# A change to a kernel

A Trainium2 kernel in raw Bass. Each change is traced through the code before it is run; then its result is given, and at the end why.

## The inputs

From the reference program:

~~~python
D_MODEL = 1024
BATCH = 1
SEQ = 128
DEPTH = 2
DEC_BATCH = 1
DEC_SEQ = 512
PAST_LEN = 128
GRID_W = 64
NORM_EPS = 1e-6
D_FF = 4 * D_MODEL
N_EVEN = (DEPTH + 1) // 2
N_ODD = DEPTH // 2
HEAD_DIM = 64
A_HEADS = 8
A_KV_HEADS = 2
A_WIDTH = A_HEADS * HEAD_DIM
A_KV_WIDTH = A_KV_HEADS * HEAD_DIM
Q_BLOCK = 128
ROPE_THETA = 10000.0
ATTN_SCALE = HEAD_DIM ** -0.5
B_HEADS = 8
B_DK = 64
B_DV = 64
B_FDIM = B_HEADS * B_DK
B_VDIM = B_HEADS * B_DV
B_CHUNK = 64
AB_SIZES = (A_WIDTH, A_KV_WIDTH, A_KV_WIDTH, B_FDIM, B_FDIM, B_FDIM, B_VDIM, B_VDIM)
AB_IN = A_WIDTH + 2 * A_KV_WIDTH + 3 * B_FDIM + 2 * B_VDIM
AB_OUT = A_WIDTH + B_VDIM
C_N = 64
C_HEADS = D_MODEL // C_N
DECAY_LORA = 64
AAA_LORA = 64
GATE_LORA = 128
LN_X_EPS = 64e-5
kernel_name = 'hybrid_dit_gqa_hgrn2_rwkv7_step'
~~~

The reference program's inputs, by name, type and shape:

~~~text
x_prompt: float32 [1, 128, 1024]
x_sample: float32 [1, 512, 1024]
cache_attn_k: float32 [1, 1, 128, 2, 64]
cache_attn_v: float32 [1, 1, 128, 2, 64]
state_hgrn_fwd: float32 [1, 1, 8, 64, 64]
state_hgrn_bwd: float32 [1, 1, 8, 64, 64]
state_rwkv_fwd: float32 [1, 1, 16, 64, 64]
state_rwkv_bwd: float32 [1, 1, 16, 64, 64]
c: float32 [1, 1024]
c_ctx: float32 [1024]
ada_w: float32 [2, 1024, 6144]
ada_b: float32 [2, 6144]
norm1_w: float32 [2, 1024]
norm2_w: float32 [2, 1024]
ab_w_in: float32 [1, 1024, 3328]
ab_w_out: float32 [1, 1024, 1024]
attn_q_norm: float32 [1, 64]
attn_k_norm: float32 [1, 64]
hgrn_lb: float32 [2, 512]
hgrn_g_norm: float32 [1, 64]
rwkv_mix: float32 [1, 6, 1024]
rwkv_wr: float32 [1, 1024, 1024]
rwkv_wk: float32 [1, 1024, 1024]
rwkv_wv: float32 [1, 1024, 1024]
rwkv_wo: float32 [1, 1024, 1024]
rwkv_w0: float32 [1, 2, 1024]
rwkv_w1: float32 [1, 2, 1024, 64]
rwkv_w2: float32 [1, 2, 64, 1024]
rwkv_a0: float32 [1, 2, 1024]
rwkv_a1: float32 [1, 2, 1024, 64]
rwkv_a2: float32 [1, 2, 64, 1024]
rwkv_g1: float32 [1, 1024, 128]
rwkv_g2: float32 [1, 128, 1024]
rwkv_k_k: float32 [1, 1024]
rwkv_k_a: float32 [1, 1024]
rwkv_r_k: float32 [1, 16, 64]
rwkv_ln_w: float32 [1, 1024]
rwkv_ln_b: float32 [1, 1024]
mlp_w1: float32 [2, 1024, 4096]
mlp_w2: float32 [2, 4096, 1024]
~~~

## The kernel

This version passes the check below. Parts that the changes do not touch are left out, as marked.

~~~python
from contextlib import ExitStack
import numpy as np
import concourse.bass as bass
from concourse import mybir
F32 = mybir.dt.float32
F32R = mybir.dt.float32r
ALU = mybir.AluOpType
ACT = mybir.ActivationFunctionType
AXX = mybir.AxisListType.X
P = 128
D = 1024
KT = D // P
NS, NP_ = 512, 128
# ... lines 14 to 28 left out
def constants():
# ... lines 30 to 40 left out
    up, down = np.where(i < 64, s < t, s > t), np.where(i < 64, s > t, s < t)
    for b in range(4):
        c[:, C_DIAG + 64 * b:C_DIAG + 64 * b + 64] = near & (up if b < 2 else down)
    c[:, C_OFF:C_OFF + 64] = ~near & up
# ... lines 45 to 72 left out
HGROUPS = 4
WB = 2048
HN = T // 2
M_NH = 8 * T
M_NL = M_NH + KT * T
M_HH = M_NL + KT * T
M_HL = M_HH + 4 * 7 * HN
M_SUM = M_HL + 4 * 8 * HN
M_W0 = M_HH + KT * 1024
M_RAW = RING - 2 * WB
M_WH = RING
M_WL = M_WH + 2 * WB
def program(nc, a, o):
    with ExitStack() as ctx:
# ... lines 87 to 95 left out
        SCW = sb("silu_c_rows", [P, KT, 32])[:, :, :]
# ... lines 97 to 101 left out
        PS = ctx.enter_context(nc.psum_tensor("psum", [P, 8, 512], F32))
        sems = {}
        def S(name):
            if name not in sems:
                sems[name] = ctx.enter_context(nc.semaphore(name))
            return sems[name]
# ... lines 108 to 123 left out
        def mm(out, lhsT, rhs, start=True, stop=True, shared=False):
            return nc.tensor.matmul(out, lhsT, rhs, start=start, stop=stop, skip_group_check=shared)
# ... lines 126 to 132 left out
        V, A, G = nc.vector, nc.scalar, nc.gpsimd
# ... lines 134 to 191 left out
        def load_blocks(sp, name, after=lambda i: None, skip=0):
            for i, (w, kt, n, _) in enumerate(stages[name]):
                if i < skip:
                    continue
# ... lines 196 to 217 left out
        def products(pe, name, act, each=None, after=lambda n: None):
            n = first_tile[name]
            for i, (_, kt, cn, tiles) in enumerate(stages[name]):
# ... lines 221 to 223 left out
                for kind, j, _x in tiles:
# ... lines 225 to 227 left out
                    for k in range(kt):
# ... lines 229 to 231 left out
                        if n in fast_of:
                            wh, wl, xh, xl, x0 = fast_operands(name, n)
# ... lines 234 to 237 left out
                            mm(PS[:, pb, 0:NS], wh[:, k, :], xh(k), start=k == 0, stop=False)
                            mm(PS[:, pb, 0:NS], wh[:, k, :], xl(k), start=False, stop=False)
                            mm(PS[:, pb, 0:NS], wl[:, k, :], xh(k), start=False, stop=k == kt - 1)
                            last = mm(PS[:, pb + 1, 0:NP_], w[:, k, 128 * j:128 * j + 128], act(i, k)[:, NS:T], **se)
                        elif kind == "cm":
                            lw = w[:, k, 128 * j:128 * j + 128]
                            mm(PS[:, pb, 0:NS], lw, act(i, k)[:, 0:NS], **se)
                            last = mm(PS[:, pb + 1, 0:NP_], lw, act(i, k)[:, NS:T], **se)
                        elif kind == "tm":
                            last = mm(PS[:, pb, 0:cn], act(i, k)[:, 128 * _x:128 * _x + 128], w[:, k, :], **se)
                        else:
                            last = mm(PS[:, pb, 0:128], act(i, k)[:, 128 * _x:128 * _x + 128], w[:, k, 128:256], **se)
                    last.then_inc(S("tile_product"), 1)
                    after(n)
                    n += 1
        def tile_list(name):
            n = first_tile[name]
            for i, (_, kt, cn, tiles) in enumerate(stages[name]):
# ... lines 256 to 260 left out
        for name in FAST:
            fast_first[name] = len(fast_n)
            for n, i, (kind, _j, _x) in tile_list(name):
                if kind == "cm" and stages[name][i][2] > 128:
                    fast_of[n] = len(fast_n)
                    fast_n.append((n, i, _j))
        def rounded(name, offset, k, n):
            return in_arena(name, offset, [P, k, n], F32R)[:, :, :]
        def pieces(name, offsets):
            return [rounded(f"{name}_w{q}", off, KT, P) for q, off in enumerate(offsets)]
# ... lines 271 to 274 left out
        OUT_H, OUT_L = ([[rounded(f"mixed{l}_{x}{k}", at + NS * k, 1, NS)[:, 0, :] for k in range(KT)] for l, at in enumerate(ats)]
                        for x, ats in (("high", (24 * T, 24 * T + 4096)), ("low", (24 * T + 4096, 40 * T))))
# ... lines 277 to 302 left out
        def fast_high(act, f):
            name, n, b, raw = fast_raw(f)
# ... lines 305 to 307 left out
            A.activation(fast_operands(name, n)[0], raw, ACT.Copy).then_inc(S("fast_high"), 1)
        def fast_low(dve, f):
            name, n, _b, raw = fast_raw(f)
            w = fast_operands(name, n)
            dve.wait_ge(S("fast_high"), f + 1)
            V.tensor_tensor(w[1], raw, w[0], ALU.subtract).then_inc(S("fast_low"), 1)
# ... lines 314 to 322 left out
        def ada_rows_pe(pe, l, b):
            i = first_block["ada1"] + LATE.index((l, b)) if late(l, b) else first_block["ada0"] + b
# ... lines 325 to 328 left out
            elif b >= 2:
                pe.wait_ge(S("ada_cols"), b - 1)
            for k in range(KT):
                st = 32 * (k % 4)
                last = mm(PS[st:st + 32, ada_bank(l, b), :], SCW[:, k, :], w[:, k, :], start=k < 4, stop=k >= 4)
            last.then_inc(S("tile_product"), 1)
# ... lines 335 to 340 left out
        def ada_act(act, l, b):
            act.wait_ge(S("tile_product"), (first_tile["ada1"] + LATE.index((l, b)) if late(l, b) else first_tile["ada0"] + b) + 1)
            if b >= 2:
                act.wait_ge(S("ada_turned"), 12 * l + b - 1)
            A.activation(AROWS[late(l, b)][:, b % 2, :], PS[:, ada_bank(l, b), :], ACT.Copy).then_inc(S("ada_rows"), 1)
# ... lines 346 to 358 left out
        def ada_dve(dve, step, l, b0, b1):
            ADA = ADAS[:, l, :, :]
            dve.wait_ge(S("ada_cols"), 12 * l + b1)
            m = slice(4 * b0, 4 * b1)
# ... lines 363 to 365 left out
            for w, (row, q) in enumerate(((R_N1, 8), (R_N2, 32))):
                if not 4 * b0 <= q < 4 * b1:
                    continue
# ... lines 369 to 374 left out
        def norm_square(act, i, k, ready, count):
            act.wait_ge(S(ready), count)
            if k >= 2:
                act.wait_ge(S("norm_squares_added"), 6 * i + max(1, k - 2))
            A.activation(unit(NORM_AT[i][k % 2]), unit(U_X + k), ACT.Square).then_inc(S("norm_square"), 1)
        def norm_pool(pool, i):
            a0, a1, total = (unit(u) for u in NORM_AT[i])
            for k in range(1, KT - 1):
                pool.wait_ge(S("norm_square"), 8 * i + k + 1)
# ... lines 384 to 392 left out
        def norm_act(act, step, i, w):
            H = unit(U_H, 8)
            sh = 0 if w == 0 else 24
            for k in range(KT):
# ... lines 397 to 399 left out
                for g, (t0, n) in enumerate(GROUPS):
# ... lines 401 to 406 left out
        def norm_pe(pe, i):
            pe.wait_ge(S("norm_squares_added"), 6 * i + 6)
            for x, last in ((unit(NORM_AT[i][2]), False), (unit(NORM_AT[i][1]), True)):
                if last:
                    pe.wait_ge(S("norm_square"), 8 * i + 8)
                mm(PS[:, 4, 0:NS], con(C_MEAN), x[:, 0:NS], start=not last, stop=last)
                ins = mm(PS[:, 5, 0:NP_], con(C_MEAN), x[:, NS:T], start=not last, stop=last)
# ... lines 414 to 436 left out
            if i == 1 and k == 0:
                for q in range(2):
                    dve.wait_ge(S(f"hgrn_final_out{q}"), 2 * 32)
            split(dve, "norm_high", "norm_split", NTMP[:, k % 2, :], NH[:, k, :], NL[:, k, :])
        NH = in_arena("norm_high", M_NH, [P, KT, T], F32R)[:, :, :]
        NL = in_arena("norm_low", M_NL, [P, KT, T], F32R)[:, :, :]
        NTMP = in_arena("norm_whole", M_HH, [P, 2, T])[:, :, :]
        HBH = in_arena("hidden_high", M_HH, [P, 4, 7, HN], F32R)[:, :, :, :]
        HRAW = in_arena("hidden", M_HL, [P, 4, 8, HN])[:, :, :, :]
        HBL = in_arena("hidden_low", M_HL, [P, 4, 8, HN], F32R)[:, :, :, :]
        WRAW = in_arena("weights", M_RAW, [P, 2, WB])[:, :, :]
        WHI = in_arena("weights_high", M_WH, [P, 2, WB], F32R)[:, :, :]
        WLO = in_arena("weights_low", M_WL, [P, 2, WB], F32R)[:, :, :]
        SUMS = in_arena("weight_sums", M_SUM, [P, 4, 4, P])[:, :, :, :]
        W0H, W0L = (in_arena(f"first_{x}", M_W0 + 1024 * q, [P, KT, P], F32R)[:, :, :] for q, x in enumerate(("high", "low")))
        def block_of(w, kt):
# ... lines 453 to 459 stand in the diff
        W_A11, W_S1, W_S2, W_A12, W_S3, W_S4, W_A22 = range(7)
# ... lines 461 to 480 stand in the diff
            return WRAW[:, g % 2, :].rearrange("p (k r n) -> p r k n", k=4, r=4)
        def split(dve, high_sem, low_sem, x, high, low):
            split_n[high_sem] = split_n.get(high_sem, 0) + 1
            V.tensor_copy(high, x).then_inc(S(high_sem), 1)
            dve.wait_ge(S(high_sem), split_n[high_sem])
            V.tensor_tensor(low, x, high, ALU.subtract).then_inc(S(low_sem), 1)
        def mlp_sp(sp, l):
            for n, (grp, kind, b) in enumerate(BLOCKS):
                g = NBLK * l + n
                if n >= 2:
                    before, what, i = BLOCKS[n - 2]
# ... lines 492 to 498 stand in the diff
                else:
                    src = a["mlp_w2"][l][1024 * grp:1024 * grp + 1024, 256 * b:256 * b + 256]
                sp.dma_start(WRAW[:, g % 2, :].rearrange("p (k n) -> p k n", k=KT), src.rearrange("(k p) n -> p k n", p=P))\
                    .then_inc(S(f"mlp_loaded{g % 2}"), 16)
# ... lines 503 to 512 stand in the diff
                        if j == 0:
# ... lines 514 to 520 stand in the diff
                                         start=k == 0 and term == 0, stop=k == KT - 1 and term == 2)
                        if k == KT - 1:
                            ins.then_inc(S("up_product"), 1)
                    return
                pe.wait_ge(S("mlp_weights_low"), UPS * l + 4 * grp + b + 1)
                for j in range(2):
                    t = 8 * grp + 2 * b + j
# ... lines 528 to 544 stand in the diff
                        pe.wait_ge(S("slot_low"), prepared_n(l, grp, i, slot_))
                        if q in (6, 7, 4):
                            pe.wait_ge(S("down_evacuated"), done_n(l, grp, i, {6: 1, 7: 6, 4: 7}[q]))
                        elif q == 3 and i:
# ... lines 549 to 558 stand in the diff
                        for term, (w, x) in enumerate(((wh, xh), (wh, xl), (wl, xh))):
                            ins = mm(PS[:, bank, 0:HN], w[:, k, :], x, start=k == 0 and term == 0 and (q in (1, 5, 2) or bank == 3),
# ... lines 561 to 568 stand in the diff
            if b >= 2:
# ... lines 570 to 580 stand in the diff
                return SUMS[:, S_OF[j], :, :]
            return quarters(NBLK * l + 8 * grp + 4 + i)[:, R_OF[j]]
        def slot_high(act, l, grp, i, j):
            wait_loaded(act, NBLK * l + 8 * grp + 4 + i)
            if i:
# ... lines 586 to 606 stand in the diff
                dve.wait_ge(S("weight_sums"), n + part)
                V.tensor_tensor(SUMS[:, 1 + part], SUMS[:, part], w[:, (0, 2)[part - 1]], ALU.add).then_inc(S("weight_sums"), 1)
        def mlp_first_block(dve, l):
            g = NBLK * l
            wait_loaded(dve, g)
            raw = block_of(WRAW[:, g % 2, :], KT)[:, :, 0:P]
            V.tensor_copy(W0H, raw).then_inc(S("first_high"), 1)
            dve.wait_ge(S("first_high"), l + 1)
# ... lines 615 to 625 stand in the diff
            def hidden(grp, b, j):
                t = 8 * grp + 2 * b + j
                act.wait_ge(S("up_product"), TILES * l + t + 1)
                h = HRAW[:, b, 2 * j:2 * j + 2, :]
                A.activation(h, PS[:, 2 * j:2 * j + 2, 0:HN], ACT.Relu).then_inc(S("up_evacuated"), 1)
                act.wait_ge(S("up_evacuated"), TILES * l + t + 1)
                A.activation(h, h, ACT.Square).then_inc(S("hidden_raw"), 1)
                act.wait_ge(S("hidden_raw"), TILES * l + t + 1)
                if j == 0:
# ... lines 635 to 690 stand in the diff
                for g, t0, t1 in ((0, 0, HN),) if half == 0 else ((0, HN, NS), (1, NS, T)):
                    x, c = X[:, m, t0:t1], t0 - HN * half
                    ins = V.scalar_tensor_tensor(x, PS[:, bank, c:c + t1 - t0], gate[:, m, g:g + 1], x, ALU.mult, ALU.add)
                return ins
            def evacuate(grp, i, q):
                n = done_n(l, grp, i, q)
                dve.wait_ge(S("down_product"), n)
                if n > 1:
                    dve.wait_ge(S("down_evacuated"), n - 1)
                bank = bank_of(i, q)
                if i == 0 and q == 5:
# ... lines 702 to 731 stand in the diff
            for k in range(KT):
                dve.wait_ge(S("norm_out"), k + 1)
                step(V.tensor_copy(IN_T[:, k % 2, :], H[:, k, 0:NS]))
                V.tensor_tensor(IN_L[:, k, :], H[:, k, 0:NS], IN_T[:, k % 2, :], ALU.subtract).then_inc(S("in_split"), 1)
            f0 = fast_first["in"]
            fast_low(dve, f0)
            dve.wait_ge(S("in_split"), KT)
            dve.wait_ge(S("tile_product"), fast_n[f0][0])
            for k in range(KT):
                V.tensor_copy(IN_H[:, k, 0:NS], H[:, k, 0:NS]).then_inc(S("fast_x"), 1)
            n0 = first_tile["in"]
            fast_low(dve, f0 + 1)
            for n in range(n0 + 11, n0 + 31):
                i, x = n - n0, tile_at("in", n)[2]
                if i < 30:
                    fast_low(dve, fast_of[n + 1])
                if 11 <= i < 16:
# ... lines 749 to 755 left out
                elif i >= 23:
# ... lines 757 to 760 left out
        def residual_dve(dve, name, gate):
# ... lines 762 to 765 left out
            for k in range(KT):
                dve.wait_ge(S("out_high"), KT * int(name[-1]) + k + 1)
                V.tensor_tensor(OUT_L[int(name[-1])][k], out_x(name, k), OUT_H[int(name[-1])][k], ALU.subtract).then_inc(S("fast_x"), 1)
            fast_low(dve, f0 + 1)
            for n, _, (_, j, m) in tile_list(name):
                dve.wait_ge(S("tile_product"), n + 1)
                pb = 2 * (n % 2)
                for g, (t0, c) in enumerate(GROUPS):
# ... lines 774 to 778 left out
                elif fast_of[n] + 2 == f0 + 8:
                    mlp_first_block(dve, int(name[-1]))
        def out_splits_act(act, step, name):
            f0 = fast_first[name]
            fast_high(act, f0)
            for k in range(KT):
                A.activation(OUT_H[int(name[-1])][k], out_x(name, k), ACT.Copy).then_inc(S("out_high"), 1)
            fast_high(act, f0 + 1)
            i = 1 + 2 * int(name[-1])
            for k in range(KT):
                if k < 6:
                    fast_high(act, f0 + 2 + k)
                norm_square(act, i, k, "tile_evacuated", first_tile[name] + k + 1)
            norm_rms(act, step, i)
        def evac_act(act, name, func, tm_dst, after=lambda n: None, gated=lambda x: False):
            first_gated = first_tile["in"] + 23
            for n, i, (kind, j, x) in tile_list(name):
                act.wait_ge(S("tile_product"), n + 1)
                pb = 2 * (n % 2)
                if gated(x) and kind == "cm":
# ... lines 799 to 803 left out
                    continue
                if kind == "cm":
                    ins = A.activation(unit(x), pair(pb), func(x))
                else:
                    dst, c = tm_dst(kind, j, x)
                    ins = A.activation(dst, PS[:, pb, 0:c], ACT.Copy)
# ... lines 810 to 823 left out
        def qk_act(act, step, n):
# ... lines 825 to 841 left out
            if i == 17:
                act.wait_ge(S("key_psum"), 1)
                A.activation(KOUT, PS[:, 7, 0:128], ACT.Copy).then_inc(S("key_out"), 1)
                act.wait_ge(S("qk_roped"), 1)
                K = unit(U_K)
                for kv in range(2):
                    r0 = 64 * kv
                    for half in range(2):
                        h = slice(64 * half, 64 * half + 64)
                        A.activation(KD[h, kv, 0:NS], K[r0:r0 + 64, 0:NS], ACT.Copy)
                        A.activation(KD[h, kv, NS:T], PS[r0:r0 + 64, 7, 128:256], ACT.Copy)
                        A.activation(KD[h, kv, T:768], K[r0:r0 + 64, NS:T], ACT.Copy)
# ... lines 854 to 893 left out
        HALF = [slice(0, 64), slice(64, 128)]
# ... lines 895 to 898 left out
        def attn_pe(pe):
            def scores(m):
# ... lines 901 to 903 left out
                for c0, n, b in ((0, NS, 0), (NS, NP_, 1)) if t < 4 else ((T, NP_, 0),):
                    for h, r in enumerate(HALF):
# ... lines 906 to 916 left out
            def values(m):
# ... lines 918 to 922 left out
                vc = slice(64 * (hp // 2), 64 * (hp // 2) + 64)
                for j in range(kt):
                    v = VA[:, 4, vc] if t == 4 else (VA[:, j, vc] if j < 4 else CK[:, 1, vc])
                    for h, r in enumerate(HALF):
# ... lines 927 to 967 left out
        def attn_act(act):
# ... lines 969 to 977 left out
            def probs_b(m):
                k = keys_of(ATT[m][1])
                act.wait_ge(S("att_inverse"), 2 * m + 2)
                A.activation(PR[m % 2][:, 1, 0:k], PR[m % 2][:, 1, 0:k], ACT.Copy, scale=att_small(m, 1)[:, 3:4])\
                    .then_inc(S("att_probs_b"), 1)
            def heads_out(m):
                hp, t = ATT[m]
                act.wait_ge(S("att_values"), m + 1)
                A.activation(unit(U_MIX + hp)[:, 128 * t:128 * t + 128], PS[:, 7, 0:128], ACT.Copy).then_inc(S("att_out"), 1)
# ... lines 987 to 1018 left out
        def hgrn_pe(pe):
            def scores(m):
# ... lines 1021 to 1024 left out
                for d in range(2):
                    t = tile_of(i, d)
                    for h in range(2):
                        r = slice(64 * h, 64 * h + 64)
# ... lines 1029 to 1040 left out
            def increments(m):
# ... lines 1042 to 1047 left out
                for d in range(2):
                    t = tile_of(i, d)
                    for x in range(2):
                        c = x if d == 0 else 1 - x
                        cr = slice(64 * c, 64 * c + 64)
                        for h in range(2):
                            r = slice(64 * h, 64 * h + 64)
# ... lines 1055 to 1057 left out
            def outputs(m):
# ... lines 1059 to 1064 left out
                for d in range(2):
                    t = tile_of(i, d)
                    for h, r in enumerate(HALF):
                        mm(PS[r, 3, 128 * d:128 * d + 128], VB[:, t, 128 * p + 64 * h:128 * p + 64 * h + 64],
                           HGM[:, m % 2, d, h, :], start=d == 0, stop=False, shared=True)
                for d in range(2):
                    t = tile_of(i, d)
                    for x in range(2):
                        c = x if d == 0 else 1 - x
                        for h, r in enumerate(HALF):
# ... lines 1075 to 1087 left out
            for m in range(NH_):
# ... lines 1089 to 1097 left out
                elif m + 1 < NH_:
# ... lines 1099 to 1106 left out
        def hgrn_dve(dve, step):
# ... lines 1108 to 1128 left out
            def mask(m):
# ... lines 1130 to 1132 left out
                for d in range(2):
                    ins = V.tensor_tensor(HGM[:, m % 2, d, :, :], PS[:, 0:2, 128 * d:128 * d + 128],
                                          con(C_HGRN + 128 * d).unsqueeze(1).broadcast_to([P, 2, 128]), ALU.mult)
                ins.then_inc(S("hgrn_masked"), 1)
            def states(m):
# ... lines 1138 to 1145 left out
                for x in range(2):
                    if 2 * i + x == 7:
                        continue
# ... lines 1149 to 1193 left out
        def hgrn_act(act, step):
# ... lines 1195 to 1205 left out
            def key_rows(m):
# ... lines 1207 to 1209 left out
                A.activation(HKT[:, m % 2, :, :].rearrange("p d c -> p (d c)"), PS[:, 2, 0:256], ACT.Copy).then_inc(S("hgrn_key_rows"), 1)
            def out(m):
# ... lines 1212 to 1215 left out
                for d in range(2):
                    t = tile_of(i, d)
                    A.activation(OD[:, d, 128 * t:128 * t + 128], PS[:, 3, 128 * d:128 * d + 128], ACT.Copy).then_inc(S("hgrn_out"), 1)
# ... lines 1219 to 1248 left out
        def hgrn_pool(pool):
# ... lines 1250 to 1253 left out
            for p in range(4):
# ... lines 1255 to 1257 left out
                for d in range(2):
                    ins = G.tensor_tensor(KE[p % 2][:, d, :].rearrange("p (c x) -> p c x", c=NCH),
                                          h_key(p, d).rearrange("p (c x) -> p c x", c=NCH),
                                          HDEC[:, p % 2, d, :].unsqueeze(2).broadcast_to([P, NCH, 64]), ALU.mult)
# ... lines 1262 to 1447 left out
        def rwkv_pe(pe):
            before = [None]
# ... lines 1450 to 1462 left out
            def side(item):
# ... lines 1464 to 1467 left out
                if kind in LORA:
# ... lines 1469 to 1472 left out
                    else:
                        lora("wa".index(kind), 0, 0, NS).then_inc(S("rwkv_lora"), 1)
# ... lines 1475 to 1562 left out
            def off_diagonal(m):
# ... lines 1564 to 1566 left out
                for hh, h, d in ALL8:
                    c0 = 128 * h + 64 * hh
                    last = mm(PS[HALF[d], 2, c0:c0 + 64], QO[m % 2][HALF[d], h, 0, hh, :], DD[HALF[d], h, 1, hh, :])
                    c0 = 128 * step_of(d, hh) + 64 * h
                    ins = mm(PS[HALF[d], 3, c0:c0 + 64], KB[m % 2][HALF[1 - d], h, d, hh, 0:64], UV[m % 2][HALF[1 - d], step_of(d, hh), 2 * d + h, :])
                last.then_inc(S("b_product"), 1)
# ... lines 1573 to 1637 left out
        def rwkv_act(act, step):
# ... lines 1639 to 1643 left out
            def side(item):
                kind, q = item
                if kind in LORA:
# ... lines 1647 to 1650 left out
                    act.wait_ge(S("rwkv_lora"), 3 * q + LORA.index(kind) + 1)
# ... lines 1652 to 1670 left out
                elif kind == "final":
# ... lines 1672 to 1674 left out
                    A.activation(STO, PS[:, 6, 0:128], ACT.Copy).then_inc(S("rwkv_final"), 1)
# ... lines 1676 to 1678 left out
                elif kind == "bonus":
                    act.wait_ge(S("rwkv_bonus_psum"), q + 1)
                    A.activation(BN[q % 2], pair(6), ACT.Copy, scale=64.0).then_inc(S("rwkv_bonus"), 1)
# ... lines 1682 to 1703 left out
            def squares(m):
                act.wait_ge(S("a_product"), 4 * m + A_PR["Q2"])
                A.activation(A1.rearrange("p d w h x -> p d (w h x)"), PS[:, 0:2, 0:256], ACT.Copy).then_inc(S("a_scalar"), 1)
            def fourths(m):
                act.wait_ge(S("a_product"), 4 * m + A_PR["Q4"])
                A.activation(A2.rearrange("p d w h x -> p d (w h x)"), PS[:, 0:2, 0:384], ACT.Copy).then_inc(S("a_scalar"), 1)
            def diagonal(m):
                act.wait_ge(S("b_product"), 8 * m + B_PR["D"])
                A.activation(DD.rearrange("p d w h x -> p d (w h x)"), PS[:, 2:4, 0:256], ACT.Copy).then_inc(S("b_scalar"), 1)
            def off_diagonal(m):
                act.wait_ge(S("b_product"), 8 * m + B_PR["N"])
                A.activation(NT.rearrange("p h w c x -> p (h w c x)"), PS[:, 2, 0:256], ACT.Copy).then_inc(S("b_scalar"), 1)
# ... lines 1716 to 1718 left out
                A.activation(XV[m % 2].rearrange("p s h v -> p (s h v)"), PS[:, 3, 0:256], ACT.Copy).then_inc(S("b_scalar"), 1)
            def turn_keys(m):
# ... lines 1721 to 1723 left out
                A.activation(BTs[m % 2].rearrange("p h d w x -> p h (d w x)"), PS[:, 6:8, 0:256], ACT.Copy).then_inc(S("b_scalar"), 1)
# ... lines 1725 to 1730 left out
            def walk_y(n, s):
# ... lines 1732 to 1734 left out
                for d in range(2):
                    t = tile_of(n % 5, d)
                    A.activation(YD[d][:, 128 * t:128 * t + 128], PS[:, 4 + d, 192:320], ACT.Copy).then_inc(S("rwkv_y"), 1)
# ... lines 1738 to 1749 left out
        def rwkv_dve(dve, step):
# ... lines 1751 to 1754 left out
            def cum(q, d):
# ... lines 1756 to 1759 left out
                V.tensor_tensor(SW[d], BC[d], SW[d], ALU.subtract).then_inc(S("rwkv_cum"), 1)
# ... lines 1761 to 1791 left out
            def gram(m):
                dve.wait_ge(S("a_product"), 4 * m + A_PR["Q"])
                V.tensor_tensor(QD.rearrange("p d w h x -> p d (w h x)"), PS[:, 0:2, 0:256],
                                con(C_DIAG, 256).unsqueeze(1).broadcast_to([P, 2, 256]), ALU.mult).then_inc(S("a_vector"), 1)
# ... lines 1796 to 1831 left out
            def side(item):
# ... lines 1833 to 1835 left out
                elif kind == "mean":
                    dve.wait_ge(S("rwkv_mean"), q + 1)
                    V.tensor_tensor(K[:, q, :], YS, pair(6), ALU.subtract).then_inc(S("rwkv_centred"), 1)
# ... lines 1839 to 1883 left out
        def rwkv_pool(pool, step):
# ... lines 1885 to 1887 left out
            def s2(n, s):
# ... lines 1889 to 1895 left out
                G.tensor_tensor(S2, st, dec.broadcast_to([P, 2, 64]), ALU.mult).then_inc(S("rwkv_s2"), 1)
# ... lines 1897 to 2008 left out
        def setup_act(act, step):
            for k in range(KT):
# ... lines 2011 to 2018 left out
                A.activation(unit(U_X + k), pair(2 * (k % 2)), ACT.Copy).then_inc(S("x_in"), 1)
# ... lines 2020 to 2022 left out
        def setup_dve(dve, step):
# ... lines 2024 to 2033 left out
            V.tensor_tensor(LB[:, 3, :], l1, LB[:, 4, :], ALU.subtract).then_inc(S("lb_max"), 1)
# ... lines 2035 to 2239 left out
~~~

## The check

Each version is built for the chip and then run in the instruction-level simulator with its race detector on. The run must end, and the outputs must be finite and agree with the reference within bounds. A version can fail by a data race, a semaphore race, a deadlock, NaN or inf, wrong values, a read of memory that it has not written, or a refusal by the build. The simulator fills memory that was never written with NaN and refuses most reads of bytes that still belong to an earlier tile.

## Change 1, to the kernel above

~~~diff
--- before.py
+++ after.py
@@ -453,7 +453,7 @@
             return w.rearrange("p (k n) -> p k n", k=kt)
         BLOCKS = [(grp, kind, b) for grp in range(HGROUPS) for kind in ("up", "down") for b in range(4)]
         NBLK = len(BLOCKS)
-        UPS, TILES, DOWNS = 4 * HGROUPS, 8 * HGROUPS, 4 * HGROUPS
+        UPS, TILES = 4 * HGROUPS, 8 * HGROUPS
         FIRST_STEPS = [(0, 0), (0, 1)] + [s for k in range(KT - 2) for s in ((1, k), (0, k + 2))] + [(1, KT - 2), (1, KT - 1)]
         split_n = {}
         H_B11, H_B12, H_B21, H_B22, H_T1, H_T3, H_T2, H_T4 = range(8)
@@ -461,20 +461,24 @@
         S_OF = {W_S3: 0, W_S1: 1, W_S2: 2, W_S4: 3}
         R_OF = {W_A11: 0, W_A12: 2, W_A22: 3}
         Q_OF = {1: (W_A11, H_B11), 5: (W_S1, H_T1), 6: (W_S2, H_T2), 2: (W_A12, H_B21), 7: (W_S3, H_T3), 3: (W_S4, H_B22), 4: (W_A22, H_T4)}
-        WALK = [[(1, 0, 3), (5, 0, 3), (2, 0, 3), (3, 0, 3), (1, 3, 4), (2, 3, 4), (6, 0, 4), (5, 3, 4), (7, 0, 4), (3, 3, 4), (4, 0, 4)]]
-        WALK += [[(q, 0, 4) for q in (1, 5, 6, 2, 7, 3, 4)]] * 3
-        DONE = [[q for q, _k0, k1 in walk if k1 == 4] for walk in WALK]
-        PREPARED = [[W_A11, W_S1, W_S2, W_A12, W_S4, W_S3, W_A22]] + [[Q_OF[q][0] for q in DONE[i]] for i in range(3)]
-        def down_n(l, grp, i):
-            return DOWNS * l + 4 * grp + i
+        WALK = [(0, q, 0, 3) for q in (1, 5, 2, 3)] + [(0, q, 3, 4) for q in (1, 2)]
+        WALK += [(0, 6, 0, 4), (0, 5, 3, 4), (0, 3, 3, 4), (0, 7, 0, 4), (1, 1, 0, 4), (0, 4, 0, 4)]
+        WALK += [(1, q, 0, 4) for q in (5, 6, 2, 7, 3, 4)] + [(i, q, 0, 4) for i in (2, 3) for q in (1, 5, 6, 2, 7, 3, 4)]
+        DONE = [(i, q) for i, q, _k0, k1 in WALK if k1 == 4]
+        PREPARED = [(0, j) for j in range(7)] + [(i + 1, Q_OF[q][0]) for i, q in DONE if i < 3]
+        SUMS_DONE = [max(n for n, (i, j) in enumerate(PREPARED) if i == d and j in S_OF) + 1 for d in range(4)]
+        def group_n(l, grp):
+            return HGROUPS * l + grp
         def done_n(l, grp, i, q):
-            return 7 * down_n(l, grp, i) + DONE[i].index(q) + 1
+            return 28 * group_n(l, grp) + DONE.index((i, q)) + 1
         def prepared_n(l, grp, i, j):
-            return 7 * down_n(l, grp, i) + PREPARED[i].index(j) + 1
+            return 28 * group_n(l, grp) + PREPARED.index((i, j)) + 1
         def bank_of(i, q):
             if i == 0 and q == 3:
                 return 3
             return 4 * (i % 2) + {1: 0, 6: 0, 7: 0, 4: 0, 5: 1, 3: 1, 2: 2}[q]
+        def tiles_of(x, g):
+            return x[:, g % 2, :].rearrange("p (j k n) -> p j k n", j=2, k=KT)
         def slots_of(x):
             return x.rearrange("p s (j k n) -> p (s j) k n", j=4, k=4)
         def quarters(g):
@@ -492,7 +496,7 @@
                     if what == "up":
                         sp.wait_ge(S("mlp_weights_low"), UPS * l + 4 * before + i + 1)
                     else:
-                        sp.wait_ge(S("slot_low"), 7 * down_n(l, before, i) + 7)
+                        sp.wait_ge(S("slot_low"), 28 * group_n(l, before) + max(x for x, (d, _j) in enumerate(PREPARED) if d == i) + 1)
                 if kind == "up":
                     c = 1024 * grp + 256 * b
                     src = a["mlp_w1"][l][:, c:c + 256]
@@ -503,10 +507,9 @@
         def wait_loaded(eng, g):
             eng.wait_ge(S(f"mlp_loaded{g % 2}"), 16 * (g // 2 + 1))
         def mlp_pe(pe, l):
-            hidden = 12 * HGROUPS * l
             def up(grp, b):
                 g = NBLK * l + 8 * grp + b
-                wh, wl = (block_of(x[:, g % 2, :], KT) for x in (WHI, WLO))
+                wh, wl = (tiles_of(x, g) for x in (WHI, WLO))
                 if grp == 0 and b == 0:
                     pe.wait_ge(S("first_low"), l + 1)
                     for j, k in FIRST_STEPS:
@@ -514,7 +517,7 @@
                             pe.wait_ge(S("norm_split"), KT * l + k + 1)
                         elif k == 0:
                             pe.wait_ge(S("mlp_weights_low"), UPS * l + 1)
-                        high, low = (wh[:, k, P:2 * P], wl[:, k, P:2 * P]) if j else (W0H[:, k, :], W0L[:, k, :])
+                        high, low = (wh[:, 1, k, :], wl[:, 1, k, :]) if j else (W0H[:, k, :], W0L[:, k, :])
                         for term, (w, x) in enumerate(((high, NH), (high, NL), (low, NH))):
                             for g2 in range(2):
                                 ins = mm(PS[:, 2 * j + g2, 0:HN], w, x[:, k, HN * g2:HN * g2 + HN],
@@ -528,17 +531,16 @@
                     if b:
                         pe.wait_ge(S("up_evacuated"), TILES * l + t - 1)
                     else:
-                        pe.wait_ge(S("down_evacuated"), 7 * down_n(l, grp - 1, 3))
-                    c = slice(128 * j, 128 * j + 128)
+                        pe.wait_ge(S("down_evacuated"), done_n(l, grp - 1, 2, 4))
                     for k in range(KT):
                         for term, (w, x) in enumerate(((wh, NH), (wh, NL), (wl, NH))):
                             for g2 in range(2):
-                                ins = mm(PS[:, 2 * j + g2, 0:HN], w[:, k, c], x[:, k, HN * g2:HN * g2 + HN],
+                                ins = mm(PS[:, 2 * j + g2, 0:HN], w[:, j, k, :], x[:, k, HN * g2:HN * g2 + HN],
                                          start=k == 0 and term == 0, stop=k == KT - 1 and term == 2)
                     ins.then_inc(S("up_product"), 1)
-            def down(grp, i):
-                h = hidden + 12 * grp
-                for q, k0, k1 in WALK[i]:
+            def down(grp):
+                h = 16 * group_n(l, grp)
+                for i, q, k0, k1 in WALK:
                     slot_, o = Q_OF[q]
                     bank = bank_of(i, q)
                     if k0 == 0:
@@ -549,10 +551,13 @@
                             pe.wait_ge(S("down_evacuated"), done_n(l, grp, i, 5))
                         elif i == 0:
                             pe.wait_ge(S("up_evacuated"), TILES * l + 8 * grp + (7 if q in (1, 5) else 8))
-                        elif down_n(l, grp, i) > 1:
-                            pe.wait_ge(S("down_evacuated"), 7 * (down_n(l, grp, i) - 1))
+                        elif i >= 2:
+                            pe.wait_ge(S("down_evacuated"), done_n(l, grp, i - 2, 4))
+                        elif group_n(l, grp):
+                            pe.wait_ge(S("down_evacuated"), 28 * group_n(l, grp))
                     if i == 0:
-                        pe.wait_ge(S("hidden_split"), h + (9 if k1 == 3 else 10 if o == H_B11 else 11 if o in (H_B21, H_B22) else 12))
+                        last = {H_B11: 1, H_B21: 2, H_B22: 2, H_T1: 3, H_T3: 3, H_T2: 4, H_T4: 4}[o]
+                        pe.wait_ge(S("hidden_split"), h + 12 + (last if k1 == 4 else 0))
                     wh, wl = (slots_of(x)[:, slot_] for x in (WHI, WLO))
                     for k in range(k0, k1):
                         xh, xl = HBH[:, k, o - (o > H_B12), :], HBL[:, k, o, :]
@@ -561,8 +566,12 @@
                                      stop=k == 3 and term == 2, shared=True)
                     if k1 == 4:
                         ins.then_inc(S("down_product"), 1)
-            for grp, kind, b in BLOCKS:
-                (up if kind == "up" else down)(grp, b)
+            for grp in range(HGROUPS):
+                for b in range(4):
+                    up(grp, b)
+                down(grp)
+        def raw_tiles(g):
+            return WRAW[:, g % 2, :].rearrange("p (k j n) -> p k j n", k=KT, j=2)
         def up_high(act, l, grp, b):
             g = NBLK * l + 8 * grp + b
             wait_loaded(act, g)
@@ -570,11 +579,12 @@
                 act.wait_ge(S("up_product"), TILES * l + 8 * grp + 2 * b - 2)
             elif grp:
                 act.wait_ge(S("down_product"), done_n(l, grp - 1, 3, (2, 4)[b]))
-            A.activation(WHI[:, g % 2, :], WRAW[:, g % 2, :], ACT.Copy).then_inc(S("mlp_weights_high"), 1)
+            A.activation(tiles_of(WHI, g).rearrange("p j k n -> p k j n"), raw_tiles(g), ACT.Copy).then_inc(S("mlp_weights_high"), 1)
         def up_low(dve, l, grp, b):
             g = NBLK * l + 8 * grp + b
             dve.wait_ge(S("mlp_weights_high"), UPS * l + 4 * grp + b + 1)
-            V.tensor_tensor(WLO[:, g % 2, :], WRAW[:, g % 2, :], WHI[:, g % 2, :], ALU.subtract)\
+            low, high = (tiles_of(x, g).rearrange("p j k n -> p k j n") for x in (WLO, WHI))
+            V.tensor_tensor(low, raw_tiles(g), high, ALU.subtract)\
                 .then_inc(S("mlp_weights_low"), 1)
         def slot_raw(l, grp, i, j):
             if j in S_OF:
@@ -586,21 +596,21 @@
                 q = next(q for q, (x, _o) in Q_OF.items() if x == j)
                 act.wait_ge(S("down_product"), done_n(l, grp, i - 1, q))
             else:
-                act.wait_ge(S("up_product"), TILES * l + 8 * grp + (6 if j < 4 else 8))
+                act.wait_ge(S("up_product"), TILES * l + 8 * grp + (6 if j < 4 else 7 if j < 6 else 8))
             if j in S_OF:
-                act.wait_ge(S("weight_sums"), 3 * down_n(l, grp, i) + {W_S3: 1, W_S1: 1, W_S2: 2, W_S4: 3}[j])
+                act.wait_ge(S("weight_sums"), 3 * (4 * group_n(l, grp) + i) + {W_S3: 1, W_S1: 1, W_S2: 2, W_S4: 3}[j])
             A.activation(slots_of(WHI)[:, j], slot_raw(l, grp, i, j), ACT.Copy).then_inc(S("slot_high"), 1)
         def slot_low(dve, l, grp, i, j):
             dve.wait_ge(S("slot_high"), prepared_n(l, grp, i, j))
             V.tensor_tensor(slots_of(WLO)[:, j], slot_raw(l, grp, i, j), slots_of(WHI)[:, j], ALU.subtract)\
                 .then_inc(S("slot_low"), 1)
         def weight_sums(dve, l, grp, i, part):
-            g, n = NBLK * l + 8 * grp + 4 + i, 3 * down_n(l, grp, i)
+            g, n = NBLK * l + 8 * grp + 4 + i, 3 * (4 * group_n(l, grp) + i)
             w = quarters(g)
             if part == 0:
                 wait_loaded(dve, g)
                 if n:
-                    dve.wait_ge(S("slot_low"), 7 * (n // 3 - 1) + max(PREPARED[i - 1].index(j) for j in S_OF) + 1)
+                    dve.wait_ge(S("slot_low"), 28 * group_n(l, grp - (i == 0)) + SUMS_DONE[i - 1])
                 V.tensor_tensor(SUMS[:, 0:2], w[:, 0:4:3], w[:, 1:2].broadcast_to([P, 2, 4, P]), ALU.add)\
                     .then_inc(S("weight_sums"), 1)
             else:
@@ -615,11 +625,11 @@
             V.tensor_tensor(W0L, raw, W0H, ALU.subtract).then_inc(S("first_low"), 1)
         def second_tile_high(act, l):
             g = NBLK * l
-            raw, high = (block_of(x[:, g % 2, :], KT)[:, :, P:2 * P] for x in (WRAW, WHI))
+            raw, high = raw_tiles(g)[:, :, 1, :], tiles_of(WHI, g)[:, 1]
             A.activation(high, raw, ACT.Copy).then_inc(S("mlp_weights_high"), 1)
         def second_tile_low(dve, l):
             g = NBLK * l
-            raw, high, low = (block_of(x[:, g % 2, :], KT)[:, :, P:2 * P] for x in (WRAW, WHI, WLO))
+            raw, high, low = raw_tiles(g)[:, :, 1, :], tiles_of(WHI, g)[:, 1], tiles_of(WLO, g)[:, 1]
             dve.wait_ge(S("mlp_weights_high"), UPS * l + 1)
             V.tensor_tensor(low, raw, high, ALU.subtract).then_inc(S("mlp_weights_low"), 1)
         def mlp_act(act, step, l):
@@ -635,56 +645,60 @@
                     A.activation(HBH[:, b, 0, :], HRAW[:, b, H_B11, :], ACT.Copy).then_inc(S("hidden_high"), 1)
                 else:
                     A.activation(HBH[:, b, 1:3, :], HRAW[:, b, H_B21:H_B22 + 1, :], ACT.Copy).then_inc(S("hidden_high"), 1)
-            def sums_high(grp, b):
-                act.wait_ge(S("hidden_sums"), UPS * l + 4 * grp + b + 1)
-                A.activation(HBH[:, b, 3:7, :], HRAW[:, b, H_T1:H_T4 + 1, :], ACT.Copy).then_inc(S("hidden_high"), 1)
-            for grp, kind, b in BLOCKS:
-                if kind == "up":
+            def sums_high(grp, b, part):
+                act.wait_ge(S("hidden_sums"), 2 * (4 * group_n(l, grp) + b) + part + 1)
+                A.activation(HBH[:, b, 3 + 2 * part:5 + 2 * part, :], HRAW[:, b, 4 + 2 * part:6 + 2 * part, :], ACT.Copy)\
+                    .then_inc(S("hidden_high"), 1)
+            for grp in range(HGROUPS):
+                for b in range(4):
                     if b < 3:
                         up_high(act, l, grp, b + 1)
                     else:
-                        for j in PREPARED[0][:4]:
+                        for j in range(4):
                             slot_high(act, l, grp, 0, j)
-                    for j in range(2):
-                        hidden(grp, b, j)
+                    hidden(grp, b, 0)
                     if b == 3:
+                        slot_high(act, l, grp, 0, W_S3)
                         slot_high(act, l, grp, 0, W_S4)
-                    sums_high(grp, b)
-                    if b == 3:
-                        for j in (W_S3, W_A22):
-                            slot_high(act, l, grp, 0, j)
-                else:
-                    if b < 3:
-                        for j in PREPARED[b + 1]:
-                            slot_high(act, l, grp, b + 1, j)
-                    elif grp + 1 < HGROUPS:
+                    hidden(grp, b, 1)
+                    for part in range(2):
+                        sums_high(grp, b, part)
+                slot_high(act, l, grp, 0, W_A22)
+                for i, q in DONE:
+                    if i < 3:
+                        slot_high(act, l, grp, i + 1, Q_OF[q][0])
+                    elif q == 2 and grp + 1 < HGROUPS:
                         up_high(act, l, grp + 1, 0)
-                    if l == 0 and grp + 1 == HGROUPS and b:
-                        for k in (2 * b - 2, 2 * b - 1):
-                            norm_square(act, 2, k, "down_evacuated", 7 * down_n(0, grp, b))
+                    if l == 0 and grp + 1 == HGROUPS and i and q == 5:
+                        for k in (2 * i - 2, 2 * i - 1):
+                            norm_square(act, 2, k, "down_evacuated", done_n(l, grp, i - 1, 4))
             if l == 0:
                 for k in (KT - 2, KT - 1):
-                    norm_square(act, 2, k, "down_evacuated", 7 * DOWNS)
+                    norm_square(act, 2, k, "down_evacuated", 28 * HGROUPS)
                 norm_rms(act, step, 2)
         def mlp_dve(dve, step, l):
             X = unit(U_X, 8)
             V.tensor_scalar(NGATE, ADAS[:, l, 40:48, :], -1.0, None, ALU.mult).then_inc(S("negative_gate"), 1)
             dve.wait_ge(S("negative_gate"), l + 1)
             def hidden(grp, b):
-                h, n = HRAW[:, b], UPS * l + 4 * grp + b
+                h, n = HRAW[:, b], 4 * group_n(l, grp) + b
                 dve.wait_ge(S("hidden_raw"), TILES * l + 8 * grp + 2 * b + 2)
-                step(V.tensor_tensor(h[:, H_T1:H_T3 + 1, :], h[:, H_B11:H_B22 + 1:3, :], h[:, H_B12:H_B12 + 1, :].broadcast_to([P, 2, HN]), ALU.subtract))
-                dve.wait_ge(S("hidden_high"), 3 * n + 1)
+                V.tensor_tensor(h[:, H_T1:H_T3 + 1, :], h[:, H_B11:H_B22 + 1:3, :], h[:, H_B12:H_B12 + 1, :].broadcast_to([P, 2, HN]), ALU.subtract)\
+                    .then_inc(S("hidden_sums"), 1)
+                dve.wait_ge(S("hidden_sums"), 2 * n + 1)
+                dve.wait_ge(S("hidden_high"), 4 * n + 1)
                 V.tensor_tensor(HBL[:, b, H_B11, :], h[:, H_B11, :], HBH[:, b, 0, :], ALU.subtract).then_inc(S("hidden_split"), 1)
                 step(V.scalar_tensor_tensor(h[:, H_T2, :], h[:, H_T1, :], -1.0, h[:, H_B22, :], ALU.mult, ALU.subtract))
                 V.scalar_tensor_tensor(h[:, H_T4, :], h[:, H_T2, :], -1.0, h[:, H_B21, :], ALU.mult, ALU.subtract).then_inc(S("hidden_sums"), 1)
-                dve.wait_ge(S("hidden_sums"), n + 1)
-                dve.wait_ge(S("hidden_high"), 3 * n + 2)
+                dve.wait_ge(S("hidden_sums"), 2 * n + 2)
+                dve.wait_ge(S("hidden_high"), 4 * n + 2)
                 V.tensor_tensor(HBL[:, b, H_B21:H_B22 + 1, :], h[:, H_B21:H_B22 + 1, :], HBH[:, b, 1:3, :], ALU.subtract).then_inc(S("hidden_split"), 1)
-                if b == 3:
-                    slot_low(dve, l, grp, 0, W_S4)
-                dve.wait_ge(S("hidden_high"), 3 * n + 3)
-                V.tensor_tensor(HBL[:, b, H_T1:H_T4 + 1, :], h[:, H_T1:H_T4 + 1, :], HBH[:, b, 3:7, :], ALU.subtract).then_inc(S("hidden_split"), 1)
+                for part in range(2):
+                    if b == 3 and part:
+                        evacuate(grp, 0, 1)
+                    dve.wait_ge(S("hidden_high"), 4 * n + 3 + part)
+                    o = slice(4 + 2 * part, 6 + 2 * part)
+                    V.tensor_tensor(HBL[:, b, o, :], h[:, o, :], HBH[:, b, 3 + 2 * part:5 + 2 * part, :], ALU.subtract).then_inc(S("hidden_split"), 1)
             def add(i, row, half, bank):
                 m = 2 * i + row
                 gate = NGATE if row else ADAS[:, l, 40:48, :]
@@ -702,30 +716,29 @@
                     add(i, 0, 1, bank)
                 row, half = {1: (0, 0), 2: (0, 0), 6: (0, 1), 3: (0, 1), 5: (1, 1), 7: (1, 1), 4: (1, 0)}[q]
                 add(i, row, half, bank).then_inc(S("down_evacuated"), 1)
-            for grp, kind, b in BLOCKS:
-                if kind == "up":
+            for grp in range(HGROUPS):
+                for b in range(4):
                     if b < 3:
                         up_low(dve, l, grp, b + 1)
                     else:
                         for part in range(3):
                             weight_sums(dve, l, grp, 0, part)
-                        for j in PREPARED[0][:4]:
+                        for j in range(6):
                             slot_low(dve, l, grp, 0, j)
                     hidden(grp, b)
-                    if b == 3:
-                        for j in (W_S3, W_A22):
-                            slot_low(dve, l, grp, 0, j)
-                    continue
-                if b < 3:
-                    weight_sums(dve, l, grp, b + 1, 0)
-                for x, q in enumerate(DONE[b]):
-                    evacuate(grp, b, q)
-                    if b < 3:
-                        if x == 0:
-                            weight_sums(dve, l, grp, b + 1, 1)
-                            weight_sums(dve, l, grp, b + 1, 2)
-                        slot_low(dve, l, grp, b + 1, PREPARED[b + 1][x])
-                    elif x == 4 and grp + 1 < HGROUPS:
+                for i, q in DONE:
+                    if (i, q) != (0, 1):
+                        evacuate(grp, i, q)
+                    if (i, q) == (0, 2):
+                        slot_low(dve, l, grp, 0, W_A22)
+                    if i < 3:
+                        if q == 1:
+                            weight_sums(dve, l, grp, i + 1, 0)
+                        elif q in (5, 2) and DONE.index((i, q)) == 7 * i + 1:
+                            weight_sums(dve, l, grp, i + 1, 1)
+                            weight_sums(dve, l, grp, i + 1, 2)
+                        slot_low(dve, l, grp, i + 1, Q_OF[q][0])
+                    elif q == 7 and grp + 1 < HGROUPS:
                         up_low(dve, l, grp + 1, 0)
         def in_dve(dve, step):
             H = unit(U_H, 8)
~~~

### Trace

1. The diff, hunk by hunk.
 - Constants: one WALK over all four down blocks; DONE and PREPARED become flat lists of 28; `group_n`, `SUMS_DONE` and `tiles_of` are new, `done_n` and `prepared_n` rewritten.
 - `mlp_sp`: the reuse wait on `slot_low` before reloading WRAW.
 - `mlp_pe`: WHI/WLO tile layout, the first-tile operands, the bank-reuse wait for `up`, the `down` waits on `hidden_split`, `down_evacuated` and `slot_low`, and a group loop.
 - `up_high`/`up_low`/`second_tile_*`: permuted views of WRAW, WHI and WLO.
 - `slot_high`/`weight_sums`: a new threshold on `up_product`; those on `weight_sums` and `slot_low` are rewritten.
 - `mlp_act`: hidden sums in two parts, new slot order, norm waits.
 - `mlp_dve`: `hidden_sums` twice per b, `hidden_split` four per b, early `evacuate(grp, 0, 1)`, and a DONE-driven order of evacuations, weight sums and slot lows.

2. The lists by hand. DONE is (0,1),(0,2),(0,6),(0,5),(0,3),(0,7),(1,1),(0,4),(1,5),(1,6),(1,2),(1,7),(1,3),(1,4), then seven each for i=2 and i=3, 28 in all. PREPARED is (0,0)..(0,6) at indices 0..6, then (1,A11) 7, (1,A12) 8, (1,S2) 9, (1,S1) 10, (1,S4) 11, (1,S3) 12, (2,A11) 13, (1,A22) 14, and so on, again 28.

3. Does the up layout agree on both sides? The writer uses `tiles_of(WHI, g).rearrange("p j k n -> p k j n")` from `raw_tiles(g)`, which is "p (k j n)" with n=128. PE reads `w[:, j, k, :]`. Element (k, j, n) agrees, and `second_tile_high` fills [:, 1], which the first block reads at `wh[:, 1, k, :]`. Closed.

4. May `slot_high` start slots 4 and 5 at `up_product` 7? Slots are 512 columns each, so slots 4..7 lie in buffer 1. Up block b=3 has odd g, buffer 1; its tile j=0 occupies columns 0..1023, which are slots 4 and 5. The seventh product is the last read of tile 0. A22 is slot 6 and waits for 8. Slots 0..3 replace block b=2, whose products end at 6. Closed.

5. Does the early evacuation deadlock? For b=3 in group 0, DVE raises `hidden_split` to 13 (B11), 14 (B21/B22), 15 (part 0), then runs `evacuate(grp, 0, 1)`, then reaches 16. PE's k 0..3 passes need 12, `slot_low` at most 6 (S4) and `up_evacuated` 7 or 8. DVE has done `for j in range(6)` before `hidden`, so `slot_low` is 6. Then (0,1,3,4) needs 13, and `down_product` becomes 1. Neither the ACT tile evacuation nor `sums_high` part 0 waits for the down path. The evacuation completes and 16 follows for T2. Closed.

6. `hidden_high` per b: B11, B21/B22, part 0, part 1, four in all; DVE waits 4n+1, 4n+2 and 4n+3+part. `hidden_sums`: two per b, ACT waits 2(...)+part+1. The counts match.

7. PSUM banks. (0,6) in bank 0 waits for done (0,1); (0,7) for (0,6); (0,4) for (0,7). (1,1) is in bank 4, i=2 waits for (0,4), i=3 for (1,4), and i=0 of the next group finds its banks handed over through `up_evacuated`. The next group's `up` waits `done_n(l, grp - 1, 2, 4)`, after the last use of banks 0..2, and i=3 uses banks 4..6. Closed.

8. Does the DVE order of slot lows agree with PREPARED? After six lows the count is 6. The DONE loop starts at (0,1): `evacuate` is skipped, `weight_sums(..., 1, 0)` runs (its wait is SUMS_DONE[0]=6, met), then `slot_low(dve, l, grp, i + 1, Q_OF[q][0])` does (1,A11). Only the next trip, (0,2), runs `evacuate(grp, 0, 2)` and `slot_low(dve, l, grp, 0, W_A22)`. The issue order is therefore (0,0..5), (1,A11), (0,A22), (1,A12): indices 6 and 7 are swapped. Count 7 means (1,A11) is done and (0,A22) is not.

9. Which waits use count 7? PE waits `prepared_n` 8 for (1,1) before it reaches (0,4), so it has both lows by the time it reads A22's WLO. ACT's `slot_high` order is A22 then (1,A11), matching 7 and 8, so `slot_high` waits are right. That leaves SP.

10. SP. For down block 2 of a group, `BLOCKS[n - 2]` is (grp, "down", 0), and the wait is `28 * group_n(l, before) + max(x for x, (d, _j) in enumerate(PREPARED) if d == i) + 1`, which for i=0 is 28·group + 7. The next instruction is `sp.dma_start(WRAW[:, g % 2, :]...)`. Down 0 and down 2 have the same g % 2, so this DMA overwrites the buffer of down block 0.

11. What does DVE still read there? `slot_low(..., 0, W_A22)` subtracts with `slot_raw(l, grp, 0, W_A22)`, which is `quarters(g)[:, R_OF[W_A22]]`, quarter 3 of that same WRAW buffer. Its increment is the eighth. The DMA is released by the seventh, from (1,A11), which precedes it in DVE order.

12. Could anything else order the DMA after that read? The SP branch has only that one wait, and the DMA has no other producer. In the other direction the read does not wait for `mlp_loaded` of down 2. So the DMA write and the DVE read are unordered, in every group and both layers. Between them DVE also has `evacuate(grp, 0, 2)`, which waits `down_product` 2, widening the window. Data from a DMA lands independently of the engine queues; the Trainium skill gives the completion semaphore as the ordering available to a kernel author, and here SP was released too early.

13. The other SP thresholds. i=1: index 14, count 15; DVE does (2,A11) at DONE index 6 and (1,A22) at index 7, matching. i=2 and i=3 follow the list too: (2,A22) is index 20, count 21, and i=3's last is count 28. Only i=0 is wrong.

14. `weight_sums` for i=2 runs at (1,1), `slot_low` then 13, and SUMS_DONE[1] is 13, with (1,S3) last. Parts 1 and 2 run at DONE indices 1, 8 and 15, which satisfy `7 * i + 1`. ACT waits for S2 of block 1 after (0,6), later than both. Closed, no cycle.

15. Weighing. No cycle or illegal operand was found, and all `slot_low` increments come from one engine in order, so the semaphore itself is not raced. The certain fault is the missing order between the down-block-2 load of WRAW and DVE's low part of A22 of down block 0. A race detector should report it in the first group of layer 0, before any value comparison; wrong values are second, should the DMA land late enough to go unnoticed.

Verdict before the run: it fails with a data race (chance of passing: 4 in 100).

### Result

The version failed with a data race.

~~~text
RaceCondition: Single-core race (core 0)
WRITE(weights_113) without proper synchronization with prior op READ(weights_113) which is DVE instruction #594, but this WRITE is only synchronized with DVE instructions through #592. The current op is SDMA packets on HWDGE queue of SP (qSPDynamicHW) engines 0,1,2,3,4,5,6,7,8,9,10,11,12,13,14,15 (#83 on engine 0).
Prior Instruction I-21273 : DVE TensorTensor wait:S[slot_high]>=7 out=[dt.float32r@weights_low_115_set+3072:[[4096, 128], [1, 512]]] in=[dt.float32@weights_113_set+384:[[4096, 128], [512, 4], [1, 128]], dt.float32r@weights_high_114_set+3072:[[4096, 128], [1, 512]]] op=AluOpType.subtract  update:S[slot_low]++1
Current Instruction I-250 :  SP DMACopy wait:S[slot_low]>=7 out=[dt.float32@weights_113_set:[[4096, 128], [256, 8], [1, 256]]] in=[dt.float32@in_mlp_w2_set+512:[[1024, 128], [131072, 8], [1, 256]]] queue=qSPDynamicHW mode=Copy oob_is_err=True cce_op=AluOpType.bypass single_packet=False ant_dge_precooked=True  update:S[mlp_loaded0]+=16
~~~

## Trying a fix

Steps 8 to 12 found it: I-250 is down block 2's load, released by `slot_low` 7; I-21273, DVE #594, is the low part of `W_A22`, making count 8. Order #592 gave 7. A repair must restore PREPARED's order, keeping every threshold true; raising only SP's wait would leave `prepared_n` wrong.

~~~diff
--- before.py
+++ after.py
@@ -730,5 +730,5 @@
                     if (i, q) != (0, 1):
                         evacuate(grp, i, q)
-                    if (i, q) == (0, 2):
+                    if (i, q) == (0, 1):
                         slot_low(dve, l, grp, 0, W_A22)
                     if i < 3:
~~~

On the (0, 1) trip DVE now makes `W_A22`'s low seventh and (1, `W_A11`)'s eighth, so SP's count 7 covers all readers of down block 0. The new risk is DVE waiting for `slot_high` 7 before evacuating (0, 2). ACT reaches that increment after `sums_high`, whose sums DVE has already supplied, so no cycle appears. A hidden race in later groups or at a layer boundary is the main remaining risk. Chance of passing: 85 in 100.

The patched version passed the check.

The run confirms that with the `W_A22` low seventh, SP's release at 7 no longer races, and that no deadlock or wrong value followed; the patched version was not run on a chip. The patch cures the fault by restoring the order of `PREPARED`, so SP's line needs no edit. The wait before the (0, 2) evacuation that the try calls a new risk is not new. The failing version already waited there for `slot_high` 8, for the (1, `W_A11`) low, and ACT makes 7 before 8. What now waits for ACT's `W_A22` high for the first time is `weight_sums(dve, l, grp, i + 1, 0)` of the (0, 1) trip, and ACT reaches that high without those sums.

The try is also too strict in saying that a repair must restore the order. By the code, a wait of SP for count 8 would order this load too, and PE's wait for 8 before (0, 4) already covers its `prepared_n` of 7, as step 9 found; that repair was not run.

## Why change 1 failed

The deciding rule comes from the code and the message: a counted wait covers only the increments issued up to that count, whichever item the list names there. In the passing kernel all seven lows of down block 0, `W_A22` included, were issued before the down loop, so SP's 7 covered them.

A chip is exposed too: the Trainium skill, in "Trainium Architecture — The Big Picture", says that engines run in parallel and synchronize only through semaphores. The load can replace the weights before DVE subtracts; whether it does depends on timing (not run).

The trace in hindsight. The trace's forecast was right. Steps 8, 10 and 11 decided it and hold: indices 6 and 7 issued in swapped order, a release at 7, and the `W_A22` read of the same buffer at the eighth increment.

Recounted: 28 entries in both lists, `SUMS_DONE` 6 and 13 for the first two blocks, SP counts 15, 21 and 28 for the other blocks.

The last clause of step 15 is wrong: a load that lands late, after DVE's read, leaves the values right, and wrong values need a load that lands before the read is over.

The message bears out step 12, that nothing else orders the load. The patched version's pass supports steps 4, 5, 7 and 14 in the simulator.

To carry over. When a flattened list supplies semaphore thresholds, write out the engine's actual increment order beside the list and test every wait, especially a DMA's buffer-reuse wait, against the item that its count really completes.
